# Four-layer network of differential attention, sliding-window attention and mLSTM layers

A Trainium2 kernel in raw Bass, and a series of changes to it. Each change is traced through the code, then its result is given.

The kernel runs four layers over 256 tokens of width 2048, in the order differential attention, sliding-window attention with sinks, mLSTM, differential attention, and then a final normalisation. The PE multiplies weights in jobs of eight pairs into the PSUM banks `acc`, and between pairs the PE, ACT and the DVE run side steps whose positions come mostly from the tables `DA`, `SW` and `ML`. The banks `tp` and `sc` carry transposes, scores and mixed values, and pass between the PE and its readers through `full` and `free` semaphores whose values come from `in_head`, `in_iter` and `in_out`. ACT does exponentials and tanh, the DVE does maxima, rope, gates and mixing, and the Pool turns sums of squares into inverse roots. Inside one engine, `Own` counts steps on a private semaphore, with `own.more` standing for the loop iterations already finished.

## The inputs

The reference program's inputs, by name, type and shape:

~~~text
x: float32 [1, 256, 2048]
positions: int32 [1, 256]
norm_g: float32 [4, 2048]
final_g: float32 [2048]
da_w_in: float32 [2, 2048, 8192]
da_w_out: float32 [2, 2048, 2048]
da_lambda: float32 [2, 4, 128]
da_subln_g: float32 [2, 256]
sw_w_in: float32 [1, 2048, 4608]
sw_w_out: float32 [1, 2048, 2048]
sw_sinks: float32 [1, 32]
ml_w_in: float32 [1, 2048, 8208]
ml_b_gates: float32 [1, 16]
ml_w_out: float32 [1, 2048, 2048]
ml_norm_g: float32 [1, 256]
~~~

## The kernel

This version passes the check below. Parts that the changes do not touch are left out, as marked.

~~~python
import math
from contextlib import ExitStack
import numpy as np
import concourse.bass as bass
from concourse import mybir
P = 128
F32 = mybir.dt.float32
F32R = mybir.dt.float32r
I32 = mybir.dt.int32
ALU = mybir.AluOpType
ACT = mybir.ActivationFunctionType
AX_X = mybir.AxisListType.X
D = 2048
S = 256
T = S // P
KC = D // P
JW = 512
PAIRS = KC // 2
RING = 8
LAG = 4
ITERS = 4
EPS = 1e-6
NEG = -1e30
THETA = 10000.0
MAGIC = 12582912.0
LAYERS = [("da", 0), ("sw", 0), ("ml", 0), ("da", 1)]
NL = len(LAYERS)
HEAD_JOBS = {"da": 0, "sw": 1, "ml": 0}
ITER_JOBS = {"da": 4, "sw": 2, "ml": 4}
OUT_JOBS = D // JW
BLK = 3 * P
DA = dict(q_evac=11, q_T=10, q_copy=14, k_evac=19, k_T=18, k_copy=22, v_evac=27,
          score=20, softmax=24, diff=(26, 28), p_T=(24, 26), p_copy=(28, 30), pv=(26, 28), ssq=(30, 32),
          g_tanh=35, gate=36, mix=37, o_T=35, o_split=39)
SW = dict(kv_evac=3, k_stage=10, v_stage=12, k_T=9, k_copy=13, q_evac=11, q_T=10, q_copy=14,
          score=12, softmax=16, p_T=14, p_copy=18, pv=16, pv7=23, sink=(20, 24), den=(22, 26),
          g_tanh=19, gate=20, mix=(23, 27), o_T=(21, 25), o_split=(25, 29))
SW_LAST = dict(pv7=22, mix=(23, 26), o_T=(21, 22), o_split=(25, 26))
ML = dict(qk_evac=11, qk_T=15, qk_copy=19, score=(17, 18), decay=(17, 18), weigh=(21, 22),
          v_evac=19, pv=(20, 21), den=25, ssq=26, comb=29, o_tanh=27,
          g_tanh=35, gate=36, mix=37, o_T=35, o_split=39)
COUNTS = {
# ... lines 43 to 62 left out
KINDS = ("start", "da", "sw", "ml")
# ... lines 64 to 74 left out
BASE = _bases()
def _counts(l, name):
    return COUNTS[name][KINDS.index("start" if l < 0 else LAYERS[l][0])]
def in_head(l, name, n):
    return BASE[name][l] + n
def in_iter(l, name, i, n):
    head, per, _ = _counts(l, name)
    return i * per + (BASE[name][l] + head + n)
def in_out(l, name, n):
    head, per, _ = _counts(l, name)
    return BASE[name][l] + head + per * ITERS + n
# ... lines 86 to 96 left out
NJOBS = len(EMPTIED_BY)
# ... lines 98 to 103 left out
class Own:
    def __init__(self, eng, sem):
        self.eng, self.sem, self.n, self.more = eng, sem, 0, 0
    def step(self, instruction):
        instruction.then_inc(self.sem, 1)
        self.n += 1
    def wait(self):
        self.eng.wait_ge(self.sem, self.more + self.n)
    def enter(self, i, per):
        self.at, self.per = self.n, per
        self.more = (i - 1) * per
    def leave(self):
        assert self.n - self.at == self.per, (self.n - self.at, self.per)
        self.n += (ITERS - 2) * self.per
        self.more = 0
OWN_STEPS = {
    ("dve", "da"): 26, ("dve", "sw"): 26, ("dve", "ml"): 7,
    ("pool", "da"): 4, ("pool", "sw"): 0, ("pool", "ml"): 2,
}
class Place:
    def __init__(self, l, phase, i, idx):
        self.l, self.kind, self.phase, self.i, self.idx = l, LAYERS[l][0], phase, i, idx
        self.period = PAIRS * ITER_JOBS[self.kind]
        self.first = isinstance(i, int)
    def due(self, when):
        if self.phase == "iter" and when == self.idx:
            return self.i
        if self.phase == "iter" and when == self.idx + self.period and not self.first:
            return self.i - 1
        if self.phase == "out" and when == self.idx + self.period:
            return ITERS - 1
        return None
    def x_due(self, when):
        n, at = divmod(self.idx, PAIRS)
        if self.phase == "out":
            return (self.l, n - 1) if at == when and n >= 1 else None
        opening = self.phase == "head" or (self.phase == "iter" and self.first and not HEAD_JOBS[self.kind])
        return (self.l - 1, OUT_JOBS - 1) if opening and self.idx == when and self.l > 0 else None
def sw_at(w, name):
    return SW_LAST[name] if w.phase == "out" else SW[name]
def walk(eng, l, pair, own=None, who=None):
# ... lines 145 to 162 left out
def build(nc, x, positions, norm_g, final_g, da_w_in, da_w_out, da_lambda, da_subln_g, sw_w_in, sw_w_out,
          sw_sinks, ml_w_in, ml_b_gates, ml_w_out, ml_norm_g, freqs, out):
    ctx = ExitStack()
    with ctx:
        def sb(name, shape, dt=F32):
            return ctx.enter_context(nc.sbuf_tensor(name, shape, dt))
        def sem(name):
            return ctx.enter_context(nc.semaphore(name))
# ... lines 171 to 179 left out
        wide = shared[:].rearrange("p (h n) -> p h n", h=8)
        th = sb("th", [P, T, JW])
        qT, kT = sb("qT", [P, 4, S]), sb("kT", [P, 4, S])
        scr = sb("scr", [P, 8, BLK])
        scr_flat = scr[:].rearrange("p a b -> p (a b)")
        pT = sb("pT", [P, 2, BLK])
        junk_o, junk_x = sb("junk_o", [P, S]), sb("junk_x", [P, JW])
        ident, ones = sb("ident", [P, P]), sb("ones", [P, P])
        tri = sb("tri", [P, P])
        masks = sb("masks", [P, 4 * P])
        mask_causal, mask_da, mask_sw = masks[:, P:2 * P], masks[:, 0:2 * P], masks[:, 2 * P:4 * P]
        mask_ml = sb("mask_ml", [P, P])
        half_pow, eps_t = sb("half_pow", [P, 4]), sb("eps_t", [P, 4])
        inv_width = {n: sb(f"inv_{n}", [P, 4]) for n in (S, D)}
        rows = sb("rows", [P, P])
        gcol = sb("gcol", [P, NL * KC + 6])
        cos_a, sin_a = sb("cos_a", [P, T, 64]), sb("sin_a", [P, T, 2, 64])
        cos_b, sin_b = sb("cos_b", [P, T, 32]), sb("sin_b", [P, T, 2, 32])
        pos_i, pos_f = sb("pos_i", [P, T], I32), sb("pos_f", [P, T])
        freq = sb("freq", [P, 96])
        lam_s, lam = sb("lam_s", [P, 2, 2]), sb("lam", [P, 2])
        sinks, sink_cur = sb("sinks", [P, 32]), sb("sink_cur", [P, 8])
        k_stage, v_stage = sb("k_stage", [P, T, 2, 64]), sb("v_stage", [P, T, 64])
        row_max, neg_max_t = sb("row_max", [P, 8, T]), sb("neg_max_t", [P, 8, T])
        exp_sum, exp_inv = sb("exp_sum", [P, 8, T]), sb("exp_inv", [P, 8, T])
        sink_t = sb("sink_t", [P, 8, T])
# ... lines 206 to 216 left out
        PAD = 64
        vs_row, gs_row = (a[0:8].rearrange("p t n -> p (t n)") for a in (vs, gs))
        RUN = T * (PAD + P)
# ... lines 220 to 223 left out
        def bank(name):
            return ctx.enter_context(nc.psum_tensor(name, [P, 512], F32))
        acc = [[bank(f"acc{b}{t}") for t in range(T)] for b in range(2)]
        tp = [bank(f"tp{b}") for b in range(2)]
        sc = [bank(f"sc{b}") for b in range(2)]
        raw_full = [sem(f"raw_full{s}") for s in range(4)]
        raw_half = [sem(f"raw_half{s}") for s in range(4)]
        hi_ready, lo_ready = sem("hi_ready"), sem("lo_ready")
        pairs_done = sem("pairs_done")
        act_emptied, dve_emptied = sem("act_emptied"), sem("dve_emptied")
        full = {n: sem(n + "_full") for n in ("tp_0", "tp_1", "sc_0", "sc_1")}
        free = {n: sem(n + "_free") for n in ("tp_0", "tp_1", "sc_0", "sc_1")}
        sig = {n: sem(n) for n in COUNTS if n not in full}
        x_summed, rstd_ready = sem("x_summed"), sem("rstd_ready")
        dve_own, act_own, pool_own = sem("dve_own"), sem("act_own"), sem("pool_own")
        scores_seen = sem("scores_seen")
        gate_dve, gate_act = sem("gate_dve"), sem("gate_act")
        x_in, small_in, wg_in, final_in = sem("x_in"), sem("small_in"), sem("wg_in"), sem("final_in")
        consts, tables, angles = sem("consts"), sem("tables"), sem("angles")
        y_gained, y_ready, y_act, stored = sem("y_gained"), sem("y_ready"), sem("y_act"), sem("stored")
        SMALL = 16 * 9
        block = ctx.enter_context(nc.Block())
        def wait_emptied(eng, l, j, i=0):
            who, value = emptied(l, j, i)
            eng.wait_ge(act_emptied if who == "act" else dve_emptied, value)
        def scale_col(l, c2):
            kind, j = LAYERS[l]
            at = NL * KC + {"da": 2 * j, "ml": 4}.get(kind, 0) + c2
            return None if kind == "sw" else gcol[:, at:at + 1]
        @block.sync
        def _(sp):
# ... lines 255 to 269 left out
            for l, (kind, n) in enumerate(LAYERS):
                w_in = {"da": da_w_in, "sw": sw_w_in, "ml": ml_w_in}[kind][n]
                w_out = {"da": da_w_out, "sw": sw_w_out, "ml": ml_w_out}[kind][n]
                def iteration(i):
                    J = LOOP0[l] + ITER_JOBS[kind] * i
# ... lines 275 to 296 left out
            for t in range(T):
                for half in range(2):
                    sp.wait_ge(y_act if half else y_ready, t + 1)
                    sp.dma_start(out[0, P * t:P * t + P, 1024 * half:1024 * half + 1024],
                                 xres[:, t, 1024 * half:1024 * half + 1024]).then_inc(stored, 16)
            sp.wait_ge(stored, 64)
        @block.gpsimd
        def _(pool):
            own = Own(pool, pool_own)
            pool.dma_start(wg_raw[:], ml_w_in[0, :, 3 * D:3 * D + 16].rearrange("(k p) n -> p k n", p=P)).then_inc(wg_in, 16)
            for t in (ident, masks, mask_ml):
                own.step(pool.memset(t[:], 0.0))
            for t in (ones, tri):
                own.step(pool.memset(t[:], 1.0))
            own.step(pool.memset(half_pow[:], -0.5))
            own.step(pool.memset(eps_t[:], EPS))
            for width, t in inv_width.items():
                own.step(pool.memset(t[:], 1.0 / width))
            own.wait()
            def select(ap, compare, fill, base, step, channel):
                pool.affine_select(out=ap, in_=ap, compare_op=compare, fill=fill, base=base,
                                   pattern=[[step, P]], channel_multiplier=channel).then_inc(consts, 1)
            select(ident[:], ALU.not_equal, 1.0, 0, -1, 1)
            for c in (1, 3):
                select(masks[:, P * c:P * c + P], ALU.is_ge, NEG, 0, -1, 1)
            select(masks[:, 2 * P:3 * P], ALU.is_gt, NEG, 0, 1, -1)
            select(mask_ml[:], ALU.is_ge, -NEG, 0, 1, -1)
            select(tri[:], ALU.is_ge, 0.0, 0, 1, -1)
            def inverse_root(to, ms, ss, width):
                n = ms.shape[1]
                own.step(pool.tensor_tensor(ms, ss, inv_width[width][:, 0:n], ALU.mult))
                own.wait()
                own.step(pool.tensor_tensor(ms, ms, eps_t[:, 0:n], ALU.add))
                own.wait()
                return pool.tensor_tensor(to, ms, half_pow[:, 0:n], ALU.pow)
            for l in range(NL + 1):
                pool.wait_ge(x_summed, l + 1)
                inverse_root(rstd[:], x_ms[:], x_sum[:], D).then_inc(rstd_ready, 1)
                pool.wait_ge(rstd_ready, 2 * l + 1)
                pool.tensor_scalar(rstd_half[:], rstd[:], 0.5, 0.0, ALU.mult, ALU.add).then_inc(rstd_ready, 1)
                if l == NL or LAYERS[l][0] == "sw":
                    continue
                kind = LAYERS[l][0]
                with pool.Fori(0, ITERS) as i:
                    own.more = i * OWN_STEPS["pool", kind]
                    if kind == "da":
                        for h in range(2):
                            pool.wait_ge(sig["ssq_done"], in_iter(l, "ssq_done", i, 2 * h + 2))
                            inverse_root(o_rs[:, h, :], o_ms[:, h, :], o_ss[:, h, :], S).then_inc(sig["o_rstd"], 1)
                    else:
                        flat = [a[:].rearrange("p a b -> p (a b)") for a in (o_rs, o_ms, o_ss)]
                        pool.wait_ge(sig["ssq_done"], in_iter(l, "ssq_done", i, 4))
                        inverse_root(*flat, S).then_inc(sig["o_rstd"], 1)
                own.more = 0
                own.n += (ITERS - 1) * OWN_STEPS["pool", kind]
        @block.scalar
        def _(act):
            def small(dst, src):
                act.dma_start(dst, src).then_inc(small_in, 16)
# ... lines 356 to 381 left out
            def x_squares(l, n):
                for t in range(T):
                    if l >= 0 or n or t:
                        act.wait_ge(sig["x_sq"], in_out(l, "x_sq", 2 * n + t))
                    act.activation(junk_x[:], xres[:, t, JW * n:JW * n + JW], ACT.Square,
                                   accum_out=x_ss[:, t, n:n + 1]).then_inc(sig["x_sq"], 1)
# ... lines 388 to 403 left out
            def tanh_half(l, J, i, b, dst, at):
                act.wait_ge(pairs_done, PAIRS * (J + 1))
                for t in range(T):
                    act.activation(dst[:, t, :], acc[b][t][:], ACT.Tanh, scale=rstd_half[:, t:t + 1])\
                       .then_inc(sig["tanh_done"], 1)
            def take(dst, name, b_ap, index):
                act.wait_ge(full[name], index + 1)
                act.activation(dst, b_ap, ACT.Copy).then_inc(free[name], 1)
# ... lines 412 to 418 left out
            def squares(l, i, h, scale=None):
                act.wait_ge(full[f"sc_{h}"], in_iter(l, f"sc_{h}", i, {"da": 3, "ml": 2}[LAYERS[l][0]]))
                for t in range(T):
                    value = in_iter(l, "ssq_done", i, 2 * h + t)
# ... lines 423 to 427 left out
            def o_turned_hi(l, i, b, index):
                turned_hi(lambda c: ot_hi[:, bass.ds(4 * i + c, 1), :].rearrange("p a n -> p (a n)"), b, f"tp_{b}",
                          index, [scale_col(l, 0), scale_col(l, 1)], None)
            def side_da(w, l):
                def job(i, j):
                    return LOOP0[l] + 4 * i + j
# ... lines 434 to 457 left out
            def side_sw(w, l):
                par = LOOP0[l] % 2
                if w.phase == "iter" and w.first and w.idx == SW["kv_evac"]:
                    evac(l, JOB0[l], 0, JOB0[l] % 2, ks)
                if (i := w.due(SW["q_evac"])) is not None:
                    evac(l, LOOP0[l] + 2 * i, i, par, qs)
                if (i := w.due(SW["k_copy"])) is not None:
                    take(kT[:, 0, :], "sc_1", sc[1][:, 0:S], in_iter(l, "sc_1", i, 0))
                if (i := w.due(SW["q_copy"])) is not None:
                    take(qT[:, 0:2, :], "tp_0", tp[0][:], in_iter(l, "tp_0", i, 0))
                for h in range(8):
                    if (i := w.due(SW["softmax"] + h)) is not None:
                        exps(l, i, h, h)
                    if h % 2 == 0 and (i := w.due(SW["p_copy"] + h)) is not None:
                        take(pT[:, 0, :], "tp_0", tp[0][:, 0:BLK], in_iter(l, "tp_0", i, 1 + h // 2))
                for g in range(2):
                    if (i := w.due(SW["sink"][g])) is not None:
                        act.wait_ge(sig["sink_arg"], in_iter(l, "sink_arg", i, g + 1))
                        part = sink_t[:, 4 * g:4 * g + 4, :]
                        act.activation(part, part, ACT.Exp).then_inc(sig["sink_exp"], 1)
                if (i := w.due(SW["g_tanh"])) is not None:
                    tanh_half(l, LOOP0[l] + 2 * i + 1, i, 1 - par, th, 0)
                for b in range(2):
                    if (i := w.due(sw_at(w, "o_split")[b])) is not None:
                        o_turned_hi(l, i, b, in_iter(l, f"tp_{b}", i, 5))
            to_view = scr_flat[:, 4 * BLK:4 * BLK + T * JW].rearrange("p (t n) -> p t n", t=T)
            def side_ml(w, l):
                def job(i, j):
                    return LOOP0[l] + 4 * i + j
                par = LOOP0[l] % 2
                if w.phase == "iter" and w.first:
                    if w.idx == 8:
                        act.wait_ge(gate_dve, 1)
                        act.activation(lf_e[:], lf_a[:], ACT.Exp).then_inc(gate_act, 1)
                        act.wait_ge(gate_dve, 2)
                        act.activation(lf_l[:], lf_u[:], ACT.Ln).then_inc(gate_act, 1)
                    if w.idx == 14:
                        act.wait_ge(full["tp_1"], in_head(l, "tp_1", 2))
                        act.activation(exp_nm[:], tp[1][:, 0:16].rearrange("p (t h) -> p t h", t=T), ACT.Exp, scale=-1.0)\
                           .then_inc(free["tp_1"], 1)
                        take(wide[:, 0:2, :], "tp_0", tp[0][:], in_head(l, "tp_0", 2))
                    if w.idx == 15:
                        take(wide[:, 2:4, :], "tp_1", tp[1][:], in_head(l, "tp_1", 2))
                    if w.idx == 16:
                        take(wide[:, 4:6, :], "tp_0", tp[0][:], in_head(l, "tp_0", 3))
                    if w.idx == 17:
                        take(wide[:, 6:8, :], "tp_1", tp[1][:], in_head(l, "tp_1", 3))
                if (i := w.due(ML["qk_evac"])) is not None:
                    evac(l, job(i, 0), i, par, qs)
                if (i := w.due(ML["qk_copy"])) is not None:
                    take(qT[:, 0:2, :], "tp_0", tp[0][:], in_iter(l, "tp_0", i, 0))
                for h in range(2):
                    if (i := w.due(ML["decay"][h])) is not None:
                        act.wait_ge(sig["decay_arg"], in_iter(l, "decay_arg", i, h + 1))
                        act.activation(scr[:, h, :], scr[:, h, :], ACT.Exp, scale=-1.0).then_inc(sig["exp_done"], 1)
                if (i := w.due(ML["v_evac"])) is not None:
                    evac(l, job(i, 1), i, 1 - par, vs)
                if (i := w.due(ML["ssq"])) is not None:
                    act.wait_ge(sig["den_inv"], in_iter(l, "den_inv", i, 1))
                    for h in range(2):
                        squares(l, i, h, scale=lambda h, t: den_i[:, h, t:t + 1])
                if (i := w.due(ML["o_tanh"])) is not None:
                    act.wait_ge(pairs_done, PAIRS * (job(i, 2) + 1))
                    for t in range(T):
                        act.activation(to_view[:, t, :], acc[par][t][:], ACT.Tanh, scale=rstd_half[:, t:t + 1])\
                           .then_inc(act_emptied, 1)
                if (i := w.due(ML["g_tanh"])) is not None:
                    tanh_half(l, job(i, 3), i, 1 - par, th, 0)
                if (i := w.due(ML["o_split"])) is not None:
                    o_turned_hi(l, i, 0, in_iter(l, "tp_0", i, 2))
                    o_turned_hi(l, i, 1, in_iter(l, "tp_1", i, 1))
            sides = {"da": side_da, "sw": side_sw, "ml": side_ml}
            def pair(w, j0, i, j, p):
                J = j0 + ITER_JOBS[w.kind] * i
# ... lines 532 to 539 left out
                if (ln := w.x_due(3)) is not None:
                    wait_emptied(act, ln[0], OUT0[ln[0]] + ln[1])
                    x_squares(*ln)
                if (ln := w.x_due(5)) is not None:
                    x_turned_hi(*ln)
                sides[w.kind](w, w.l)
            for l in range(NL):
                walk(act, l, pair)
            wait_emptied(act, NL - 1, NJOBS - 1)
            x_squares(NL - 1, OUT_JOBS - 1)
            act.wait_ge(rstd_ready, 2 * NL + 1)
            for t in range(T):
                act.wait_ge(y_gained, t + 1)
                half = xres[:, t, 1024:2048]
                act.activation(half, half, ACT.Copy, scale=rstd[:, t:t + 1]).then_inc(y_act, 1)
        @block.tensor
        def _(pe):
            def fill_wait(name, index):
                if not isinstance(index, int) or index > 0:
                    pe.wait_ge(free[name], index)
            def turn(dst, src, last=None):
                n = src.shape[0]
                m = pe.transpose(dst, src, ident[0:n, 0:n])
                if last is not None:
                    m.then_inc(full[last], 1)
            def turn_eight(src, index):
                for b in range(2):
                    fill_wait(f"tp_{b}", index[b])
                    for c in range(2):
                        for t in range(T):
                            turn(tp[b][:, S * c + P * t:S * c + P * t + P],
                                 src(t)[:, P * (2 * b + c):P * (2 * b + c) + P],
                                 f"tp_{b}" if c + t == 2 else None)
            def x_turn(l, n):
                if l < NL - 1:
                    turn_eight(lambda t: xres[:, t, JW * n:JW * n + JW], [in_out(l, f"tp_{b}", n) for b in range(2)])
# ... lines 576 to 582 left out
            def three(out_ap, k_hi, k_lo, m_hi, m_lo, start, stop):
                pe.matmul(out_ap, k_hi, m_hi, start=start, stop=False)
                pe.matmul(out_ap, k_hi, m_lo, start=False, stop=False)
                return pe.matmul(out_ap, k_lo, m_hi, start=False, stop=stop)
            def mixed(l, i, h, p_of, index, index_full):
                name = f"sc_{h}"
                fill_wait(name, index)
                v = vs[:, :, S * h:S * h + S]
                pe.matmul(sc[h][:, 0:S], p_of(0), v[:, 0, :], start=True, stop=True)
                pe.matmul(sc[h][:, S:2 * S], p_of(1), v[:, 0, :], start=True, stop=False)
                pe.matmul(sc[h][:, S:2 * S], p_of(2), v[:, 1, :], start=False, stop=True).then_inc(full[name], 1)
            def side_da(w, l):
# ... lines 595 to 600 left out
                for m in range(4):
                    if (i := w.due(DA["score"] + m)) is not None:
                        for b in range(2):
                            pe.wait_ge(free[f"tp_{b}"], in_iter(l, f"tp_{b}", i, 2))
                        name, s = f"sc_{m % 2}", sc[m % 2]
                        fill_wait(name, in_iter(l, name, i, m // 2))
                        pe.matmul(s[:, 0:P], qT[:, m, 0:P], kT[:, m, 0:P], start=True, stop=True)
                        pe.matmul(s[:, P:BLK], qT[:, m, P:S], kT[:, m, :], start=True, stop=True).then_inc(full[name], 1)
                for h in range(2):
                    if (i := w.due(DA["p_T"][h])) is not None:
                        pe.wait_ge(sig["diff_done"], in_iter(l, "diff_done", i, 2 * h + 2))
                        fill_wait(f"tp_{h}", in_iter(l, f"tp_{h}", i, 2))
                        for c in range(3):
                            turn(tp[h][:, P * c:P * c + P], scr[:, 2 * h, P * c:P * c + P], f"tp_{h}" if c == 2 else None)
                    if (i := w.due(DA["pv"][h])) is not None:
                        pe.wait_ge(free[f"tp_{h}"], in_iter(l, f"tp_{h}", i, 3))
                        wait_emptied(pe, l, LOOP0[l] + 2, i)
                        mixed(l, i, h, lambda c: pT[:, h, P * c:P * c + P], in_iter(l, f"sc_{h}", i, 2), None)
                if (i := w.due(DA["o_T"])) is not None:
                    for b in range(2):
                        pe.wait_ge(free[f"sc_{b}"], in_iter(l, f"sc_{b}", i, 3))
                    turn_eight(lambda t: gs[:, t, :], [in_iter(l, f"tp_{b}", i, 3) for b in range(2)])
            def side_sw(w, l):
                if (i := w.due(SW["k_T"])) is not None:
                    pe.wait_ge(sig["k_staged"], in_iter(l, "k_staged", i, 1))
                    fill_wait("sc_1", in_iter(l, "sc_1", i, 0))
                    for t in range(T):
                        turn(sc[1][:, P * t:P * t + P], k_stage[:, t, :, :].rearrange("p a n -> p (a n)"),
                             "sc_1" if t == 1 else None)
                if (i := w.due(SW["q_T"])) is not None:
                    pe.wait_ge(sig["roped"], in_iter(l, "roped", i, 2))
                    turn_eight(lambda t: qs[:, t, :], [in_iter(l, f"tp_{b}", i, 0) for b in range(2)])
                for h in range(8):
                    if (i := w.due(SW["pv"] + h if h < 7 else sw_at(w, "pv7"))) is not None:
                        b, g = h % 2, h // 4
                        pe.wait_ge(free[f"tp_{b}"], in_iter(l, f"tp_{b}", i, 2 + h // 2))
                        pe.wait_ge(sig["v_staged"], in_iter(l, "v_staged", i, 1))
                        if h % 4 == 0:
                            fill_wait("sc_1", in_iter(l, "sc_1", i, 1 + g))
                        o0, o1 = (sc[1][:, S * t + 64 * (h % 4):S * t + 64 * (h % 4) + 64] for t in range(T))
                        pe.matmul(o0, pT[:, b, 0:P], v_stage[:, 0, :], start=True, stop=True)
                        pe.matmul(o1, pT[:, b, P:2 * P], v_stage[:, 0, :], start=True, stop=False)
                        m = pe.matmul(o1, pT[:, b, 2 * P:BLK], v_stage[:, 1, :], start=False, stop=True)
                        if h % 4 == 3:
                            m.then_inc(full["sc_1"], 1)
                for h in range(8):
                    if (i := w.due(SW["score"] + h)) is not None:
                        if h == 0:
                            for b in range(2):
                                pe.wait_ge(free[f"tp_{b}"], in_iter(l, f"tp_{b}", i, 1))
                            pe.wait_ge(free["sc_1"], in_iter(l, "sc_1", i, 1))
                        fill_wait("sc_0", in_iter(l, "sc_0", i, h))
                        part = slice(64 * (h % 2), 64 * (h % 2) + 64)
                        q, k = qT[part, h // 2, :], kT[part, 0, :]
                        pe.matmul(sc[0][:, 0:P], q[:, 0:P], k[:, 0:P], start=True, stop=True)
                        pe.matmul(sc[0][:, P:BLK], q[:, P:S], k[:, :], start=True, stop=True).then_inc(full["sc_0"], 1)
                for h in range(8):
                    if (i := w.due(SW["p_T"] + h)) is not None:
                        b = h % 2
                        pe.wait_ge(sig["exp_done"], in_iter(l, "exp_done", i, 2 * h + 2))
                        fill_wait(f"tp_{b}", in_iter(l, f"tp_{b}", i, 1 + h // 2))
                        for c in range(3):
                            turn(tp[b][:, P * c:P * c + P], scr[:, h, P * c:P * c + P], f"tp_{b}" if c == 2 else None)
                for b in range(2):
                    if (i := w.due(sw_at(w, "o_T")[b])) is not None:
                        pe.wait_ge(free["sc_1"], in_iter(l, "sc_1", i, 2 + b))
                        fill_wait(f"tp_{b}", in_iter(l, f"tp_{b}", i, 5))
                        for c in range(2):
                            for t in range(T):
                                turn(tp[b][:, S * c + P * t:S * c + P * t + P],
                                     gs[:, t, P * (2 * b + c):P * (2 * b + c) + P], f"tp_{b}" if c + t == 2 else None)
            def gates(w, l):
# ... lines 673 to 686 left out
                if w.idx == 8:
                    pe.wait_ge(gate_dve, 4)
                    fill_wait("tp_0", in_head(l, "tp_0", 1))
                    for n, src in enumerate((rcol[:, 0, :], rcol[:, 2, :], F_t[:, 0, :], F_t[:, 1, :])):
                        turn(tp[0][0:8, P * n:P * n + P], src, "tp_0" if n == 3 else None)
                if w.idx == 10:
                    pe.wait_ge(gate_dve, 5)
                    fill_wait("tp_1", in_head(l, "tp_1", 1))
                    for t in range(T):
                        turn(tp[1][:, 8 * t:8 * t + 8], m_r[:, t, :], "tp_1" if t == 1 else None)
                for n in range(4):
                    if w.idx == 10 + n:
                        b = n % 2
                        fill_wait(f"tp_{b}", in_head(l, f"tp_{b}", 2 + n // 2))
                        pe.matmul(tp[b][:], ones[0:8, :], scr_flat[0:8, 512 * n:512 * n + 512], start=True, stop=True)\
                          .then_inc(full[f"tp_{b}"], 1)
            def side_ml(w, l):
                if w.phase == "iter" and w.first:
                    gates(w, l)
                if (i := w.due(ML["qk_T"])) is not None:
                    wait_emptied(pe, l, LOOP0[l], i)
                    turn_eight(lambda t: qs[:, t, :], [in_iter(l, f"tp_{b}", i, 0) for b in range(2)])
                for h in range(2):
                    if (i := w.due(ML["score"][h])) is not None:
                        for b in range(2):
                            pe.wait_ge(free[f"tp_{b}"], in_iter(l, f"tp_{b}", i, 1))
                        fill_wait(f"sc_{h}", in_iter(l, f"sc_{h}", i, 0))
                        pe.matmul(sc[h][:, 0:S], kT[:, h, 0:P], qT[:, h, :], start=True, stop=True)
                        pe.matmul(sc[h][:, S:BLK], kT[:, h, P:S], qT[:, h, P:S], start=True, stop=True)\
                          .then_inc(full[f"sc_{h}"], 1)
                    if (i := w.due(ML["pv"][h])) is not None:
                        wait_emptied(pe, l, LOOP0[l] + 1, i)
                        pe.wait_ge(free[f"sc_{h}"], in_iter(l, f"sc_{h}", i, 1))
                        mixed(l, i, h, lambda c: scr[:, 2 + h, P * c:P * c + P], in_iter(l, f"sc_{h}", i, 1), None)
                        if h == 0:
                            fill_wait("tp_0", in_iter(l, "tp_0", i, 1))
                        a = [scr[:, 2 + h, P * c:P * c + P] for c in range(3)]
                        pe.matmul(tp[0][:, 2 * h:2 * h + 1], a[0], ones[:, 0:1], start=True, stop=True)
                        pe.matmul(tp[0][:, 2 * h + 1:2 * h + 2], a[1], ones[:, 0:1], start=True, stop=False)
                        m = pe.matmul(tp[0][:, 2 * h + 1:2 * h + 2], a[2], ones[:, 0:1], start=False, stop=True)
                        if h == 1:
                            m.then_inc(full["tp_0"], 1)
                if (i := w.due(ML["o_T"])) is not None:
                    for b in range(2):
                        pe.wait_ge(free[f"sc_{b}"], in_iter(l, f"sc_{b}", i, 2))
                    turn_eight(lambda t: gs[:, t, :], [in_iter(l, "tp_0", i, 2), in_iter(l, "tp_1", i, 1)])
# ... lines 733 to 742 left out
            def pair(w, j0, i, j, p):
                J = j0 + ITER_JOBS[w.kind] * i
# ... lines 745 to 772 left out
        def _(dve):
            own = Own(dve, dve_own)
            def chain(instruction):
                own.step(instruction)
                own.wait()
            TWO_PI = 2 * math.pi
# ... lines 779 to 781 left out
            LIM = 3.1415925
# ... lines 783 to 785 left out
            for t in range(T):
                chain(dve.tensor_scalar(ang, freq[:], pos_f[:, t:t + 1], None, ALU.mult))
                for shift, dst_a, dst_b in ((0.25, cos_a[:, t, :], cos_b[:, t, :]),
# ... lines 789 to 799 left out
                    if shift:
                        own.step(last)
                        own.wait()
                    else:
                        last.then_inc(angles, 1)
# ... lines 805 to 816 left out
            own.step(dve.tensor_copy(gcol[:, 0:70], tp[0][:, 0:70]))
            own.wait()
            inits = [0.8 - 0.6 * math.exp(-0.3 * l) for l, (kind, _) in enumerate(LAYERS) if kind == "da"]
            for j, init in enumerate(inits):
# ... lines 821 to 829 left out
            own.step(dve.tensor_tensor(wg_lo[:], wg_raw[:], wg_hi[:].bitcast(F32), ALU.subtract))
            own.wait()
            dve.memset(k_stage[:], 0.0).then_inc(tables, 1)
            dve.tensor_copy(junk_o[:, 0:1], tp[0][:, 0:1]).then_inc(free["tp_0"], 1)
# ... lines 834 to 855 left out
            def sum_squares(l):
                dve.wait_ge(sig["x_sq"], in_out(l, "x_sq", 8))
                dve.tensor_reduce(x_sum[:], x_ss[:], AX_X, ALU.add).then_inc(x_summed, 1)
            for n in range(OUT_JOBS):
                x_turned_lo(-1, n)
            sum_squares(-1)
            dve.wait_ge(consts, 6)
            def take(dst, name, b_ap, index):
                dve.wait_ge(full[name], index + 1)
                dve.tensor_copy(dst, b_ap).then_inc(free[name], 1)
            def rope(buf, t, heads, half, cos, sin, width, before):
                if not isinstance(before, int) or before > 0:
                    dve.wait_ge(sig["roped"], before)
# ... lines 869 to 871 left out
                c = cos[:, t, :].unsqueeze(1).unsqueeze(1).to_broadcast([P, heads, 2, half])
                own.step(dve.tensor_tensor(a, xv, c, ALU.mult))
                for side in range(2):
                    s = sin[:, t, side, :].unsqueeze(1).to_broadcast([P, heads, half])
                    own.step(dve.tensor_tensor(b[:, :, side, :], xv[:, :, 1 - side, :], s, ALU.mult))
                own.wait()
                dve.tensor_tensor(buf[:, t, 0:width], rope_a[:, 0:width], rope_b[:, 0:width], ALU.add)\
                   .then_inc(sig["roped"], 1)
            def row_maxima(l, i, m, slot, bank, index, mask):
                kind = LAYERS[l][0]
                name = f"sc_{bank}"
                dve.wait_ge(full[name], index + 1)
                dve.sem_inc(scores_seen)
                s = sc[bank]
                own.step(dve.tensor_tensor_reduce(scr[:, slot, 0:P], s[:, 0:P], mask_causal, 1.0, -3e38, ALU.add,
                                                  ALU.max, row_max[:, slot, 0:1]))
                dve.tensor_tensor_reduce(scr[:, slot, P:BLK], s[:, P:BLK], mask, 1.0, -3e38, ALU.add,
                                         ALU.max, row_max[:, slot, 1:2]).then_inc(free[name], 1)
                own.wait()
                dve.wait_ge(free[name], index + 1)
                if kind == "da":
                    op = dve.tensor_scalar(neg_max_t[:, slot, :], row_max[:, slot, :], -(128 ** -0.5), None, ALU.mult)
                else:
                    op = dve.tensor_scalar(neg_max_t[:, slot, :], row_max[:, slot, :], -(64 ** -0.5),
                                           sink_cur[:, slot:slot + 1], ALU.mult, ALU.min)
                op.then_inc(sig["neg_max"], 1)
            def gate(l, J, i, b, base_ap=None):
                dve.wait_ge(pairs_done, PAIRS * (J + 1))
                for t in range(T):
                    if base_ap is None:
                        dve.wait_ge(sig["tanh_done"], in_iter(l, "tanh_done", i, t + 1))
                        own.step(dve.tensor_scalar(th[:, t, :], th[:, t, :], 1.0, 0.5, ALU.add, ALU.mult))
                    else:
                        own.step(dve.tensor_scalar(base_ap[:, t, :], base_ap[:, t, :], 1.0, 0.25, ALU.add, ALU.mult))
                        own.wait()
                        dve.wait_ge(sig["tanh_done"], in_iter(l, "tanh_done", i, t + 1))
                        own.step(dve.scalar_tensor_tensor(th[:, t, :], th[:, t, :], 1.0, base_ap[:, t, :], ALU.add, ALU.mult))
                own.wait()
                for t in range(T):
                    dve.scalar_tensor_tensor(gs[:, t, :], acc[b][t][:], rstd[:, t:t + 1], th[:, t, :], ALU.mult, ALU.mult)\
                       .then_inc(dve_emptied, 1)
            def mix(l, i, factors):
                wait_emptied(dve, l, LOOP0[l] + 3, i)
                for h in range(2):
# ... lines 916 to 921 left out
            def side_da(w, l):
# ... lines 923 to 938 left out
                for h in range(2):
                    if (i := w.due(DA["diff"][h])) is not None:
# ... lines 941 to 945 left out
                        for t, c in enumerate(blocks):
                            e1 = scr[:, 2 * h + 1, c]
                            own.step(dve.tensor_scalar(e1, e1, exp_inv[:, 2 * h + 1, t:t + 1], None, ALU.mult))
                        own.wait()
                        for t, c in enumerate(blocks):
                            dve.scalar_tensor_tensor(scr[:, 2 * h, c], scr[:, 2 * h, c], exp_inv[:, 2 * h, t:t + 1],
# ... lines 952 to 963 left out
            def side_sw(w, l):
# ... lines 965 to 991 left out
                        dve.wait_ge(sig["neg_max"], in_iter(l, "neg_max", i, 4 * g + 4))
                        minus = sink_cur[:, four].unsqueeze(2).to_broadcast([P, 4, T])
                        dve.tensor_tensor(sink_t[:, four, :], neg_max_t[:, four, :], minus, ALU.subtract)\
                           .then_inc(sig["sink_arg"], 1)
                    if (i := w.due(SW["den"][g])) is not None:
                        dve.wait_ge(sig["sink_exp"], in_iter(l, "sink_exp", i, g + 1))
                        dve.wait_ge(sig["exp_done"], in_iter(l, "exp_done", i, 8 * g + 8))
                        chain(dve.tensor_tensor(exp_sum[:, four, :], exp_sum[:, four, :], sink_t[:, four, :], ALU.add))
                        own.step(dve.reciprocal(exp_inv[:, four, :], exp_sum[:, four, :]))
                if (i := w.due(SW["gate"])) is not None:
                    gate(l, LOOP0[l] + 2 * i + 1, i, 1 - par)
                for g in range(2):
                    if (i := w.due(sw_at(w, "mix")[g])) is not None:
                        four = slice(4 * g, 4 * g + 4)
                        wait_emptied(dve, l, LOOP0[l] + 1, i)
                        dve.wait_ge(full["sc_1"], in_iter(l, "sc_1", i, 2 + g))
                        own.wait()
                        for t in range(T):
                            o = sc[1][:, S * t:S * t + S].rearrange("p (h n) -> p h n", h=4)
                            tmp = th[:, t, S * g:S * g + S]
                            inv = exp_inv[:, four, t:t + 1].to_broadcast([P, 4, 64])
                            own.step(dve.tensor_tensor(tmp.rearrange("p (h n) -> p h n", h=4), o, inv, ALU.mult))
                        own.wait()
                        for t in range(T):
                            part = gs[:, t, S * g:S * g + S]
                            op = dve.tensor_tensor(part, part, th[:, t, S * g:S * g + S], ALU.mult)
                            if t == 1:
                                op.then_inc(free["sc_1"], 1)
                for b in range(2):
                    if (i := w.due(sw_at(w, "o_split")[b])) is not None:
                        o_turned_lo(l, i, b, in_iter(l, f"tp_{b}", i, 5), b)
            def gates(w, l):
                if w.idx == 6:
                    chain(dve.memset(vs_row[:, 0:2 * RUN], -3e38))
                if w.idx == 7:
# ... lines 1027 to 1029 left out
                    dve.scalar_tensor_tensor(gz[:, 1, :], tp[0][:, 16:32], rstd[:, 1:2], gbias[:], ALU.mult, ALU.add)\
                       .then_inc(free["tp_0"], 1)
                    own.wait()
                    dve.wait_ge(free["tp_0"], in_head(l, "tp_0", 1))
                    z = gz[:, :, 8:16]
                    dve.scalar_tensor_tensor(lf_a[:], z, -1.0, z, ALU.mult, ALU.min).then_inc(gate_dve, 1)
                if w.idx == 8:
                    dve.wait_ge(gate_act, 1)
                    dve.tensor_scalar(lf_u[:], lf_e[:], 1.0, None, ALU.add).then_inc(gate_dve, 1)
                    dve.wait_ge(gate_dve, 2)
                    chain(dve.scalar_tensor_tensor(lf[:], lf_u[:], -1.0, lf_e[:], ALU.add, ALU.subtract))
# ... lines 1041 to 1043 left out
                    chain(dve.tensor_tensor(lf[:], lf[:], lf_l[:], ALU.subtract))
                    dve.scalar_tensor_tensor(lf[:], gz[:, :, 8:16], 0.0, lf[:], ALU.min, ALU.add).then_inc(gate_dve, 1)
                if w.idx == 10:
                    dve.wait_ge(full["tp_1"], in_head(l, "tp_1", 1))
# ... lines 1048 to 1050 left out
                    chain(dve.tensor_tensor(rcol[:, 0, :], gz[:, 0, 0:8], F_t[:, 0, :], ALU.subtract))
                    dve.tensor_tensor(rcol[:, 1, :], rcol[:, 0, :], F_t[:, 2, :], ALU.add).then_inc(gate_dve, 1)
                if w.idx == 12:
                    dve.wait_ge(full["tp_0"], in_head(l, "tp_0", 2))
# ... lines 1055 to 1057 left out
                    dve.wait_ge(free["tp_0"], in_head(l, "tp_0", 2))
                    own.wait()
                    src, dst = run_a, run_b
                    for step in (1, 2, 4, 8, 16, 32, 64):
# ... lines 1062 to 1137 left out
            def pair(w, j0, i, j, p):
                J = j0 + ITER_JOBS[w.kind] * i
# ... lines 1140 to 1165 left out
_INS = ["x", "positions", "norm_g", "final_g", "da_w_in", "da_w_out", "da_lambda", "da_subln_g", "sw_w_in", "sw_w_out",
        "sw_sinks", "ml_w_in", "ml_b_gates", "ml_w_out", "ml_norm_g"]
def kernel(**inputs):
# ... lines 1169 to 1176 left out
    for name, a in given.items():
        arrays[f"in_{name}_dram"] = a
        args.append(nc.dram_tensor(f"in_{name}_dram", a.shape, _mybir.dt.from_np(a.dtype), kind="ExternalInput").ap())
    args.append(nc.dram_tensor("out_0_dram", (1, S, D), F32, kind="ExternalOutput").ap())
# ... lines 1181 to 1184 left out
~~~

## The check

Each version is built for the chip and then run in the instruction-level simulator with its race detector on. The run must end, and the outputs must be finite and agree with the reference within bounds. A version can fail by a data race (a PSUM bank conflict among them), a semaphore race, a deadlock, NaN or inf, wrong values, a read of memory that it has not written, or a refusal by the build. The simulator fills memory that was never written with NaN and refuses most reads of bytes that still belong to an earlier tile.

## Change 1, to the kernel above

~~~diff
--- before.py
+++ after.py
@@ -118,7 +118,7 @@
         self.more = 0
 OWN_STEPS = {
     ("dve", "da"): 26, ("dve", "sw"): 26, ("dve", "ml"): 7,
-    ("pool", "da"): 4, ("pool", "sw"): 0, ("pool", "ml"): 2,
+    ("pool", "da"): 2, ("pool", "sw"): 0, ("pool", "ml"): 1,
 }
 class Place:
     def __init__(self, l, phase, i, idx):
@@ -189,8 +189,7 @@
         masks = sb("masks", [P, 4 * P])
         mask_causal, mask_da, mask_sw = masks[:, P:2 * P], masks[:, 0:2 * P], masks[:, 2 * P:4 * P]
         mask_ml = sb("mask_ml", [P, P])
-        half_pow, eps_t = sb("half_pow", [P, 4]), sb("eps_t", [P, 4])
-        inv_width = {n: sb(f"inv_{n}", [P, 4]) for n in (S, D)}
+        half_pow = sb("half_pow", [P, 4])
         rows = sb("rows", [P, P])
         gcol = sb("gcol", [P, NL * KC + 6])
         cos_a, sin_a = sb("cos_a", [P, T, 64]), sb("sin_a", [P, T, 2, 64])
@@ -309,9 +308,6 @@
             for t in (ones, tri):
                 own.step(pool.memset(t[:], 1.0))
             own.step(pool.memset(half_pow[:], -0.5))
-            own.step(pool.memset(eps_t[:], EPS))
-            for width, t in inv_width.items():
-                own.step(pool.memset(t[:], 1.0 / width))
             own.wait()
             def select(ap, compare, fill, base, step, channel):
                 pool.affine_select(out=ap, in_=ap, compare_op=compare, fill=fill, base=base,
@@ -323,11 +319,9 @@
             select(mask_ml[:], ALU.is_ge, -NEG, 0, 1, -1)
             select(tri[:], ALU.is_ge, 0.0, 0, 1, -1)
             def inverse_root(to, ms, ss, width):
+                own.step(pool.tensor_scalar(ms, ss, 1.0 / width, EPS, ALU.mult, ALU.add))
+                own.wait()
                 n = ms.shape[1]
-                own.step(pool.tensor_tensor(ms, ss, inv_width[width][:, 0:n], ALU.mult))
-                own.wait()
-                own.step(pool.tensor_tensor(ms, ms, eps_t[:, 0:n], ALU.add))
-                own.wait()
                 return pool.tensor_tensor(to, ms, half_pow[:, 0:n], ALU.pow)
             for l in range(NL + 1):
                 pool.wait_ge(x_summed, l + 1)
@@ -881,7 +875,6 @@
                 kind = LAYERS[l][0]
                 name = f"sc_{bank}"
                 dve.wait_ge(full[name], index + 1)
-                dve.sem_inc(scores_seen)
                 s = sc[bank]
                 own.step(dve.tensor_tensor_reduce(scr[:, slot, 0:P], s[:, 0:P], mask_causal, 1.0, -3e38, ALU.add,
                                                   ALU.max, row_max[:, slot, 0:1]))
~~~

The change replaces the two constant-tile steps in `inverse_root` by one `tensor_scalar` with immediates, drops `eps_t` and `inv_width`, halves the pool entries of `OWN_STEPS`, and removes the `sem_inc(scores_seen)` from `row_maxima`. Two things are to be checked: whether the pool entries of `OWN_STEPS` equal the `own.step` calls of one `Fori` iteration, and whether no engine's wait depends on `scores_seen`.

Six memsets go through `own.step`: `ident`, `masks`, `mask_ml`, `ones`, `tri` and `half_pow`. The new `inverse_root` makes one `own.step`, the `tensor_scalar`; the `pow` increments `rstd_ready` or `o_rstd` instead. The call for layer 0 brings `own.n` to 7. A `da` iteration calls it twice, so its waits ask for 2i + 8 and 2i + 9, exactly the counts that its own writes of `ms` produce. After the loop `own.n` is 9 + 3 × 2 = 15, and four iterations have added 8 to 7. An `ml` iteration calls it once, and its entry is 1. Every `own.wait()` therefore covers the `ms` that `pow` reads, which still holds `ss / width + EPS`.

`scores_seen` is a variable of its own, outside `full`, `free` and `sig`, and no printed line waits on it. In `row_maxima` the scores arrive through `full[name]`, the bank is released by `free[name]` on the second reduction, and the maxima leave through `sig["neg_max"]`. Without the bare increment all three counts, and the DVE's `own` count, stay as they were.

Verdict: it passes the check.

Result: the version passed the check.

## Change 2, to the kernel above

~~~diff
--- before.py
+++ after.py
@@ -118,7 +118,7 @@
         self.more = 0
 OWN_STEPS = {
     ("dve", "da"): 26, ("dve", "sw"): 26, ("dve", "ml"): 7,
-    ("pool", "da"): 4, ("pool", "sw"): 0, ("pool", "ml"): 2,
+    ("pool", "da"): 2, ("pool", "sw"): 0, ("pool", "ml"): 1,
 }
 class Place:
     def __init__(self, l, phase, i, idx):
~~~

The change sets the pool entries of `OWN_STEPS` to 2 for `da` and 1 for `ml`, and leaves `inverse_root` as it is. Two things are to be checked: whether these entries equal the increments of `pool_own` in one `Fori` iteration, and whether each `own.wait()` in `inverse_root` covers the write of `ms` just before it in every iteration and later layer.

`inverse_root` has two calls of `own.step`, the multiply by `inv_width` and the add of `eps_t`. A `da` iteration calls it for two heads, which adds 4 to `pool_own`, and an `ml` iteration adds 2. The entries say 2 and 1, so `own.more` grows at half the true rate.

Nine memsets and the layer 0 call bring `own.n` to 11. Iteration 0 of the first `da` loop waits for 12, 13, 14 and 15, all exact. In iteration 1 the multiply for head 0 writes `o_ms` and makes the count 16, but the wait after it asks for 2 + 12 = 14. The count was already 15, as the last wait of iteration 0 required. The add of `eps_t` may thus read `o_ms` while that multiply is unfinished, which is a data race. Later layers fall further behind.

The GPSIMD page of the Trainium skill states this danger for partitions that a different Q7 core wrote. Here each core reads back its own partitions, so what is broken is the check's ordering rule.

Verdict: it fails with a data race.

Result: the version failed with a data race.

~~~text
RaceCondition: Single-core race (core 0)
READ(o_ms) without proper synchronization with prior op WRITE(o_ms) which is Pool instruction #32, but this READ is only synchronized with Pool instructions through #31.
Prior Instruction I-921 :  PL TensorTensor wait:S[ssq_done]>=R[Pool_tmp_918] out=[dt.float32@o_ms_set:[[4, 128], [1, 2]]] in=[dt.float32@o_ss_set:[[4, 128], [1, 2]], dt.float32@inv_256_set:[[4, 128], [1, 2]]] op=AluOpType.mult  update:S[pool_own]++1
Current Instruction I-927 :  PL TensorTensor wait:S[pool_own]>=R[Pool_tmp_924] out=[dt.float32@o_ms_set:[[4, 128], [1, 2]]] in=[dt.float32@o_ms_set:[[4, 128], [1, 2]], dt.float32@eps_t_set:[[4, 128], [1, 2]]] op=AluOpType.add  update:S[pool_own]++1
~~~

## Change 3, on top of change 1

~~~diff
--- before.py
+++ after.py
@@ -235,7 +235,6 @@
         sig = {n: sem(n) for n in COUNTS if n not in full}
         x_summed, rstd_ready = sem("x_summed"), sem("rstd_ready")
         dve_own, act_own, pool_own = sem("dve_own"), sem("act_own"), sem("pool_own")
-        scores_seen = sem("scores_seen")
         gate_dve, gate_act = sem("gate_dve"), sem("gate_act")
         x_in, small_in, wg_in, final_in = sem("x_in"), sem("small_in"), sem("wg_in"), sem("final_in")
         consts, tables, angles = sem("consts"), sem("tables"), sem("angles")
@@ -472,7 +471,7 @@
                 if (i := w.due(SW["g_tanh"])) is not None:
                     tanh_half(l, LOOP0[l] + 2 * i + 1, i, 1 - par, th, 0)
                 for b in range(2):
-                    if (i := w.due(sw_at(w, "o_split")[b])) is not None:
+                    if (i := w.due(SW["o_split"][b])) is not None:
                         o_turned_hi(l, i, b, in_iter(l, f"tp_{b}", i, 5))
             to_view = scr_flat[:, 4 * BLK:4 * BLK + T * JW].rearrange("p (t n) -> p t n", t=T)
             def side_ml(w, l):
@@ -543,7 +542,7 @@
             x_squares(NL - 1, OUT_JOBS - 1)
             act.wait_ge(rstd_ready, 2 * NL + 1)
             for t in range(T):
-                act.wait_ge(y_gained, t + 1)
+                act.wait_ge(y_ready, T + 1)
                 half = xres[:, t, 1024:2048]
                 act.activation(half, half, ACT.Copy, scale=rstd[:, t:t + 1]).then_inc(y_act, 1)
         @block.tensor
@@ -615,6 +614,14 @@
                         pe.wait_ge(free[f"sc_{b}"], in_iter(l, f"sc_{b}", i, 3))
                     turn_eight(lambda t: gs[:, t, :], [in_iter(l, f"tp_{b}", i, 3) for b in range(2)])
             def side_sw(w, l):
+                for b in range(2):
+                    if (i := w.due(SW["o_T"][b])) is not None:
+                        pe.wait_ge(free["sc_1"], in_iter(l, "sc_1", i, 2 + b))
+                        fill_wait(f"tp_{b}", in_iter(l, f"tp_{b}", i, 5))
+                        for c in range(2):
+                            for t in range(T):
+                                turn(tp[b][:, S * c + P * t:S * c + P * t + P],
+                                     gs[:, t, P * (2 * b + c):P * (2 * b + c) + P], f"tp_{b}" if c + t == 2 else None)
                 if (i := w.due(SW["k_T"])) is not None:
                     pe.wait_ge(sig["k_staged"], in_iter(l, "k_staged", i, 1))
                     fill_wait("sc_1", in_iter(l, "sc_1", i, 0))
~~~

The change deletes `scores_seen`, takes ACT's `o_split` from `SW`, makes ACT's last loop wait on `y_ready` instead of `y_gained`, and adds an `o_T` block at the head of PE's `side_sw`. Two things are to be checked: whether `side_sw` fills each `tp` bank exactly once per `o_T` index, and whether `y_ready` reaches `T + 1` only after `xres`'s upper half is gained.

`SW["o_T"]` is (21, 25), and outside the "out" phase `sw_at` returns the same table, so the new block and the old one at the end of `side_sw` both come due. At step 21 the new block, for `b` = 0, waits on `free["sc_1"]` and `free["tp_0"]`, issues four transposes into `tp[0]` and raises `full["tp_0"]`. The same call issues three `pv` matmuls for head 5 and three `p_T` transposes for head 7. The old block then finds its identical waits already met and transposes into `tp[0]` four more times.

ACT's `o_turned_hi` is handed index 5 of `tp_0`, the fill that the first block completes. It may read `tp[0]` while the second four transposes write that bank. The PSUM page of the Trainium skill says that the hardware does not arbitrate such a pair, so a chip is harmed too.

ACT's wait for `y_ready` at `T + 1` = 3, one above the 2 that SP asks for, stands after `walk` has gone through every layer. The bank conflict in the `sw` layer is met before it.

Verdict: it fails with a data race.

Result: the version failed with a data race.

~~~text
PsumBankConflict: PSUM bank conflict (core 0): Activation READ(tp0) and the earlier PE WRITE(tp0) both use PSUM bank 4, partitions 0-31, and nothing orders them: the earlier instruction is PE instruction #2597 and engine Activation is only synchronized with PE instructions through #2587. Two engines may not access one 2048-byte PSUM bank within the same 32-partition quadrant at the same time, reads included and whether or not their bytes overlap (here partitions 0-127 on PE and 0-127 on Activation): the bank is one single-ported RAM per partition and the hardware does not arbitrate. On trn2 the NEFF runs to completion and NRT reports TRAINIUM_NC_ERROR_TYPE_PSUM_COLLISION (NRT_EXEC_COMPLETED_WITH_ERR, code 1004), a colliding read can return corrupted data and a colliding Activation or DVE write is mostly dropped; measured for every pairing of a PE write, an Activation read or write and a DVE read or write in one block, clean across quadrants and across banks. Order the two with a semaphore wait, or put them on different banks. (neuron-cc's scheduler fences such pairs, in a pass concourse does not run; Tile serializes the accesses to each PSUM bank.)
[cut]
~~~
